# A change to a kernel

A Trainium2 kernel in Tile. Each change is traced through the code before it is run; then its result is given, and at the end why.

## The inputs

From the reference program:

~~~python
D_MODEL = 1024
BATCH = 1
SEQ = 1024
DEPTH = 1
N_META = 16
GRID_W = 64
HEAD_DIM = 64
BLOCK = 128
A_HEADS = 4
B_HEADS = 8
NA_ROWS_MAX = 8
NA_COLS = 16
C_HEADS = 8
C_KV_HEADS = 2
WINDOW = 128
T5_BUCKETS = 32
T5_MAX_DIST = 128
D_FF = 2816
N_BRANCH = 3
BRANCH_W = 512
A_COLS = 3 * A_HEADS * 2 * HEAD_DIM
B_COLS = 3 * B_HEADS * HEAD_DIM
C_COLS = (C_HEADS + 2 * C_KV_HEADS) * HEAD_DIM
IN_COLS = A_COLS + B_COLS + C_COLS
EPS = 1e-6
NEG = -1e30
kernel_name = "hybrid_gated_diff_natten_swa_encoder"
_drawn_inputs = setup_inputs
def setup_inputs(seed: int = 0) -> dict:
    key = jax.random.key(seed)
    ks = jax.random.split(key, 24)
    f32 = jnp.float32
    D = D_MODEL
    def nrm(k, shape, scale):
        return jax.random.normal(k, shape, f32) * scale
    def gain(k, shape):
        return 1.0 + 0.05 * jax.random.normal(k, shape, f32)
    return {
        "x": nrm(ks[0], (BATCH, SEQ, D), 1.0),
        "meta_tokens": nrm(ks[1], (N_META, D), 1.0),
        "t5_table": nrm(ks[2], (T5_BUCKETS, A_HEADS + C_HEADS), 0.5),
        "norm_ffn1": gain(ks[3], (DEPTH, D)),
        "w_ffn1_in": nrm(ks[4], (DEPTH, D, 2 * D_FF), D ** -0.5),
        "w_ffn1_out": nrm(ks[5], (DEPTH, D_FF, D), D_FF ** -0.5),
        "norm_mix": gain(ks[6], (DEPTH, D)),
        "w_in": nrm(ks[7], (DEPTH, D, IN_COLS), D ** -0.5),
        "lambda_q1": nrm(ks[8], (DEPTH, HEAD_DIM), 0.1),
        "lambda_k1": nrm(ks[9], (DEPTH, HEAD_DIM), 0.1),
        "lambda_q2": nrm(ks[10], (DEPTH, HEAD_DIM), 0.1),
        "lambda_k2": nrm(ks[11], (DEPTH, HEAD_DIM), 0.1),
        "subln_gain": gain(ks[12], (DEPTH, 2 * HEAD_DIM)),
        "natten_rpb": nrm(ks[13], (DEPTH, B_HEADS, 2 * NA_ROWS_MAX - 1, 2 * NA_COLS - 1), 0.5),
        "sink_logits": nrm(ks[14], (DEPTH, C_HEADS), 0.5),
        "w_branch": nrm(ks[15], (DEPTH, N_BRANCH, BRANCH_W, D), BRANCH_W ** -0.5),
        "w_gate": nrm(ks[16], (DEPTH, N_BRANCH, D, D), D ** -0.5),
        "w_out": nrm(ks[17], (DEPTH, D, D), D ** -0.5),
        "norm_ffn2": gain(ks[18], (DEPTH, D)),
        "w_ffn2_in": nrm(ks[19], (DEPTH, D, 2 * D_FF), D ** -0.5),
        "w_ffn2_out": nrm(ks[20], (DEPTH, D_FF, D), D_FF ** -0.5),
        "final_norm": gain(ks[21], (D,)),
    }
def setup_inputs(seed=0):
    import zlib
    import numpy as np
    out = dict(_drawn_inputs(seed))
    spreads = {}
    factors = {'lambda_k1': 8.0,
     'lambda_q2': 8.0,
     'subln_gain': 3.041,
     'sink_logits': 72.43,
     'norm_ffn2': 3.164}
    for name, (base, spread) in spreads.items():
        noise = np.random.default_rng([zlib.crc32(name.encode()), seed]).standard_normal(out[name].shape)
        drawn = base * np.exp(spread * noise) if base else spread * noise
        out[name] = __import__('jax').numpy.asarray(drawn.astype(out[name].dtype))
    for name, factor in factors.items():
        out[name] = (out[name] * factor).astype(out[name].dtype)
    return out
~~~

## The kernel

This version passes the check below. Parts that the changes do not touch are left out, as marked.

~~~python
import math
from contextlib import ExitStack
import concourse.bass as bass
import concourse.tile as tile
from concourse import mybir
from concourse.masks import make_identity
from concourse._compat import with_exitstack
F32 = mybir.dt.float32
F32R = mybir.dt.float32r
AF = mybir.ActivationFunctionType
ALU = mybir.AluOpType
P = 128
D = 1024
S = 1024
NM = 16
NT = S + NM
KT = D // P
DFF = 2816
NHT = DFF // P
EPS = 1e-6
BIG = 1e30
REL_A = 2064
REL_C = 512
REL_M = 160
NVEC = REL_A + REL_C + REL_M
WB = 128
W1 = NT // 4
W2 = S // 4
SLOT = (0, 1, 3, 4, 5, 6, 2)
class Trunk:
    def __init__(self, ctx, tc, a):
        self.ctx, self.tc, self.nc, self.a = ctx, tc, tc.nc, a
        self.rr = 0
    def setup(self):
        nc, tc, ctx, a = self.nc, self.tc, self.ctx, self.a
        self.cp = ctx.enter_context(tc.tile_pool(name="cp", bufs=1))
        self.pp = ctx.enter_context(tc.tile_pool(name="pp", bufs=1, space=bass.MemoryType.PSUM))
        self.dr = ctx.enter_context(tc.tile_pool(name="dr", bufs=1, space=bass.MemoryType.DRAM))
        cp = self.cp
        self.ident = cp.tile([P, P], F32, name="ident")
        make_identity(nc, self.ident)
        self.ones = cp.tile([P, P], F32, name="ones")
        nc.vector.memset(self.ones, 1.0)
        self.o1024 = cp.tile([P, 2], F32, name="o1024")
# ... lines 45 to 52 stand in the diff
        nc.vector.memset(self.zero16, 0.0)
        self.onec = cp.tile([P, NM], F32, name="onec")
        nc.vector.memset(self.onec, 1.0)
        self.R = cp.tile([P, NT], F32, name="R")
        self.gT = cp.tile([P, 25], F32, name="gT")
        self.g08 = cp.tile([P, 1], F32, name="g08")
        self.lamc = cp.tile([P, 2], F32, name="lamc")
        self.nsink = cp.tile([P, 8], F32, name="nsink")
        self.t15 = cp.tile([P, 8], F32, name="t15")
        self.h1d = self.dr.tile([KT, P, S], F32, name="h1d")
        self.h2t = self.dr.tile([8, P, D], F32, name="h2t")
        self.opd = self.dr.tile([3, 2, 7, P, 4 * W1], F32, name="opd")
        self.actd = self.dr.tile([NHT, P, S], F32, name="actd")
        self.optd = self.dr.tile([3, 2, 7, P, 1024], F32, name="optd")
        self.yd = self.dr.tile([12, P, S], F32, name="yd")
        self.gd = self.dr.tile([3 * KT, P, S], F32, name="gd")
        self.vecd = self.dr.tile([12, NVEC], F32, name="vecd")
        self.repA = self.dr.tile([P, 4 * REL_A], F32, name="repA")
        self.repC = self.dr.tile([P, 8 * (REL_C + REL_M)], F32, name="repC")
        self.rpbd = self.dr.tile([120, WB], F32, name="rpbd")
        self.repB = self.dr.tile([64, 120 * WB], F32, name="repB")
    BANKS = {"d": 1, "s": 3, "t": 3, "o": 1}
    DT = "stdstost"
    def ps(self, tag):
        return self.pp.tile([P, 512], F32, tag="ps_" + tag, name="ps_" + tag, bufs=self.BANKS[tag])
    def psd(self):
        tag = self.DT[self.rr % len(self.DT)]
        self.rr += 1
        return self.ps(tag)
    def copy_r(self, out, in_, scale=1.0):
        self.nc.scalar.activation(out, in_, AF.Copy, scale=scale)
# ... lines 84 to 88 left out
    def wcols(self, w, col, sub=None, raw=None):
        nc, wp = self.nc, self.wp
        if raw is None:
            raw = wp.tile([P, D], F32, tag="wr", name="wr", bufs=1)
# ... lines 93 to 96 left out
        H, L = (self.up.tile([P, 512], F32R, tag=tag, name=tag, bufs=4) for tag in ("wH", "wL"))
# ... lines 98 to 101 left out
    def dense(self, ps, W, XH, XL, c0, n, nk=KT):
        mm = self.nc.tensor.matmul
        order = self.KORD if nk == KT else range(nk)
        for i, k in enumerate(order):
            H, L = W[k // 4]
            ks = slice(k % 4 * P, (k % 4 + 1) * P)
            mm(ps[:, :n], H[:, ks], XH[k][:, c0:c0 + n], start=(i == 0), stop=False)
            mm(ps[:, :n], H[:, ks], XL[k][:, c0:c0 + n], start=False, stop=False)
            mm(ps[:, :n], L[:, ks], XH[k][:, c0:c0 + n], start=False, stop=(i == nk - 1))
    pre = {}
    def ahead(self, W, col, chunks, tags):
        for (c0, n), tag in zip(chunks, tags):
            self.pre[col, c0] = ps = self.ps(tag)
            self.dense(ps, W, self.uh, self.ul, c0, n)
    def proj(self, box, col, c0, n):
        ps = self.pre.pop((col, c0), None)
        if ps is None:
            ps = self.dps()
            self.dense(ps, box["W"], self.uh, self.ul, c0, n)
        return ps
    def wfirst(self, col):
        W = self.W0.pop(col, None)
        return self.wcols(self.w_in, col, self.sub_pool) if W is None else W
    def new_u(self):
        self.uh = [self.up.tile([P, NT], F32R, tag=f"uh{k}", name=f"uh{k}") for k in range(KT)]
        self.ul = [self.up.tile([P, NT], F32R, tag=f"ul{k}", name=f"ul{k}") for k in range(KT)]
    def split_u(self, k, h, gcol, c0, n):
        g = self.gT[:, gcol + k:gcol + k + 1]
        self.nc.scalar.activation(self.uh[k][:, c0:c0 + n], h, AF.Copy, scale=g)
# ... lines 131 to 137 stand in the diff
            grp = [blocks[i]]
            while i + len(grp) < len(blocks) and len(grp) < 3 and blocks[i + len(grp)][2] == P and grp[0][2] == P:
                grp.append(blocks[i + len(grp)])
            n = grp[0][2]
            w = n * len(grp)
# ... lines 143 to 160 stand in the diff
        while i < len(blocks):
            b, n = blocks[i][0], blocks[i][2]
            k = 1
            while i + k < len(blocks) and blocks[i + k][2] == n:
                k += 1
            cs = slice(b, b + k)
# ... lines 167 to 175 stand in the diff
        for i, n in enumerate(("norm_ffn1", "norm_mix", "norm_ffn2")):
            nc.scalar.dma_start(out=cs[8 * i:8 * i + 8], in_=a[n][0].rearrange("(k p) -> k p", p=P))
        nc.scalar.dma_start(out=cs[24:25], in_=a["subln_gain"])
        pg = self.psd()
        nc.tensor.transpose(pg[:, :25], cs[:25, :], self.ident[:25, :25])
        nc.vector.tensor_copy(self.gT, pg[:, :25])
        nc.vector.tensor_scalar_mul(self.g08, pg[:, 24:25], 1.0 - 0.2)
    def load_x(self, pool, hT, blocks):
        nc, a = self.nc, self.a
        for b, c0, n in blocks:
            p1, th, tl = self.slot_tags(pool, 1, 6 if b == 8 else b % 7)
            xt = p1.tile([P, D], F32, tag=tl, name="xt")
            src = a["meta_tokens"] if b == 8 else a["x"][0, b * P:(b + 1) * P, :]
            nc.sync.dma_start(out=xt[:n], in_=src)
            for kq in range(2):
                ps = self.psd()
                for k in range(4):
                    nc.tensor.transpose(ps[:, k * n:(k + 1) * n], xt[:n, (4 * kq + k) * P:(4 * kq + k + 1) * P],
                                        self.ident[:n, :n])
                src = ps[:, :4 * n].rearrange("p (k c) -> p k c", c=n)
                dst = hT[:, 4 * kq:4 * kq + 4, c0:c0 + n]
                if kq or 4 <= b < 8:
                    nc.scalar.copy(dst, src)
                else:
                    nc.vector.tensor_copy(dst, src)
            sq = p1.tile([P, D], F32, tag=th, name="sq0")
            st = pool.tile([P, 2], F32, tag="st", name="st", bufs=4)
            nc.scalar.activation(sq[:n], xt[:n], AF.Square, accum_out=st[:n, 0:1])
            nc.vector.tensor_scalar(out=st[:n, 0:1], in0=st[:n, 0:1], scalar1=1.0 / D, scalar2=EPS,
                                    op0=ALU.mult, op1=ALU.add)
            nc.gpsimd.tensor_tensor(out=st[:n, 1:2], in0=st[:n, 0:1], in1=self.mhalf[:n, 0:1], op=ALU.pow)
            self.rstd_rows(st, [(1, c0, n)], pool)
    BW = 384
    def bias_steps(self, pool):
        nc, a = self.nc, self.a
        def lam():
            lt = pool.tile([P, 4, 64], F32, tag="lt", name="lt")
            for i, n in enumerate(("lambda_q1", "lambda_k1", "lambda_q2", "lambda_k2")):
                nc.gpsimd.dma_start(out=lt[:, i, :], in_=a[n].broadcast_to([P, 64]))
            ls = pool.tile([P, 2], F32, tag="st", name="ls", bufs=4)
            for i in range(2):
                nc.vector.tensor_tensor_reduce(out=lt[:, 2 * i, :], in0=lt[:, 2 * i, :], in1=lt[:, 2 * i + 1, :],
                                               scale=1.0, scalar=0.0, op0=ALU.mult, op1=ALU.add,
                                               accum_out=ls[:, i:i + 1])
            le = pool.tile([P, 2], F32, tag="st", name="le", bufs=4)
            nc.scalar.activation(le, ls, AF.Exp)
# ... lines 222 to 252 left out
        def rpb():
            rt = pool.tile([120, WB], F32, tag="lt", name="rt")
            nc.vector.memset(rt, 0.0)
            nc.gpsimd.dma_start(out=rt[:, 48:79], in_=a["natten_rpb"][0].rearrange("h r c -> (h r) c"))
            nc.vector.tensor_scalar_mul(rt, rt, -1.0)
            nc.gpsimd.dma_start(out=self.rpbd, in_=rt)
# ... lines 259 to 262 left out
    def skew(self, rep, rows, row_w, off, dims):
        src = rep[0:1, 0:1]
        return bass.AP(tensor=src.tensor, offset=src.offset + off, ap=[[row_w - 1, rows]] + [list(d) for d in dims])
    def slot_tags(self, pool, b, i):
        z = self.zmap(b, i)
        if z is None:
# ... lines 269 to 280 left out
    def build_b(self, pool, bt, w, blk, h, gcol, c0, tags):
# ... lines 282 to 289 left out
        for q, t in ((0, b11), (1, b12), (3, b22), (2, b21)):
            hs = slice((q % 2) * w, (q % 2) * w + w)
            rs = slice(c0 + hs.start, c0 + hs.stop)
            for kk in range(4):
                k = kk + 4 * (q // 2)
                nc.vector.scalar_tensor_tensor(
                    out=t[:, kk * w:(kk + 1) * w], in0=h[:, k, hs], scalar=self.gT[:, gcol + k:gcol + k + 1],
                    in1=self.R[:, rs], op0=ALU.mult, op1=ALU.mult)
# ... lines 298 to 301 left out
        t2, t3, t4 = b11, b12, b21
        tt(out=t1, in0=b12, in1=b11, op=ALU.subtract)
        tt(out=t2, in0=b22, in1=t1, op=ALU.subtract)
        tt(out=t3, in0=b22, in1=b12, op=ALU.subtract)
        tt(out=t4, in0=t2, in1=b21, op=ALU.subtract)
        for i, src in ((2, t2), (3, t3), (4, t1), (6, b22), (5, t4)):
# ... lines 308 to 320 left out
    def station(self, pool, srcs, nk=4):
        nc = self.nc
        n = nk * P
        ra = self.up.tile([P, D], F32, tag="wr", name="ra")
        rb = pool.tile([P, D], F32, tag="wr2", name="rb")
        a11, a12, a21, a22 = raw = [r[:, o:o + n] for r in (ra, rb) for o in (0, 512)]
        for t, src in zip(raw, srcs):
            nc.sync.dma_start(out=t.rearrange("p (k c) -> p k c", c=P), in_=src)
        s1 = pool.tile([P, 512], F32, tag="s1", name="s1")[:, :n]
        s2 = pool.tile([P, 512], F32, tag="s2", name="s2")[:, :n]
        tt = nc.gpsimd.tensor_tensor
        def mats(i):
            if i == 0:
                tt(out=s1, in0=a21, in1=a22, op=ALU.add)
                tt(out=s2, in0=s1, in1=a11, op=ALU.subtract)
                tt(out=a21, in0=a11, in1=a21, op=ALU.subtract)
            src = (a11, a12, s2, a21, s1, a22, s2)[i]
            W = self.wsplit(src)
            if i == 2:
                tt(out=s2, in0=a12, in1=s2, op=ALU.subtract)
            return W
        return mats
    def products(self, mats, bts, w, nk, evac, after=None):
        mm = self.nc.tensor.matmul
        for i in range(7):
            H, L = mats(i)
            for b, bt in bts:
# ... lines 348 to 350 left out
                ps = self.psd()[:, :w]
                for x, (ks, (bH, bL), cs) in enumerate(sl):
                    mm(ps, H[:, ks], bH[:, cs], start=(x == 0), stop=False)
                    mm(ps, H[:, ks], bL[:, cs], start=False, stop=False)
                for x, (ks, (bH, bL), cs) in enumerate(sl):
                    mm(ps, L[:, ks], bH[:, cs], start=False, stop=(x == nk - 1))
                evac(b, i, ps)
            if after is not None:
                after(i)
    def vadd(self, out, a, b, op=ALU.add):
        self.nc.vector.tensor_tensor(out=out, in0=a, in1=b, op=op)
    def ffn_in(self, pool, w_in, bt, w, second, emit, after):
        nc = self.nc
        units = [(0, (0,)), (1, (0,)), (0, (1,)), (1, (1,))] + [(j, (0, 1)) for j in range(2, NHT)]
        for x, (j, blks) in enumerate(units):
# ... lines 366 to 395 left out
    def ffn_out(self, bt, w, srcs, build, groups, scratch, cview, done):
        nks = (4, 4, 3)
        for c, nk in enumerate(nks):
# ... lines 399 to 435 left out
    def ffn1(self, hT):
# ... lines 437 to 439 left out
        with tc.tile_pool(name="f1", bufs=1, reuse_waits="tile") as pool:
# ... lines 441 to 443 left out
            self.load_x(pool, hT, [(8, 0, NM)] + [(b, NM + P * b, P) for b in range(4)])
            self.build_b(pool, bt, w, 0, hT[:, :, 0:2 * w], 0, 0, ("oA0", "oT0", "e0"))
            acts = {}
            nxt = [[None] * 7, [None] * 7]
            def second():
                self.load_x(pool, hT, [(b, NM + P * b, P) for b in range(4, 8)])
                self.build_b(pool, bt, w, 1, hT[:, :, 2 * w:4 * w], 0, 2 * w, ("oA1", "oT1", "e1"))
            side = self.bias_steps(pool)
            def emit(j, b, g, u):
# ... lines 453 to 458 left out
                nc.vector.scalar_tensor_tensor(out=o[:, q:q + 2, :].rearrange("p i w -> p (i w)"), in0=g, scalar=0.5,
                                               in1=u, op0=ALU.mult, op1=ALU.mult)
                if j % 2 == 0:
                    return
                t = pool.tile([P, 4, w], F32, tag=f"oT{b}", name="tsum")
                self.tsums([t[:, i, :] for i in range(4)], *(o[:, i, :] for i in range(4)))
                c, kk = j // 8, (j // 2) % 4
                dst = self.opd[c, b][:, :, kk * w:(kk + 1) * w].rearrange("s p w -> p s w")
                nc.sync.dma_start(out=dst[:, 0, :], in_=o[:, 0, :])
                nc.sync.dma_start(out=dst[:, 1:3, :], in_=o[:, 2:4, :])
                nc.sync.dma_start(out=dst[:, 3:7, :], in_=t)
            def build(c, b, i, nk):
                return self.load_b(pool, b, i, w, self.opd[c, b, SLOT[i], :, :nk * w], nk)
            def after(i):
                for b in range(2):
                    nxt[b][i] = build(0, b, i, 4)
            self.ffn_in(pool, a["w_ffn1_in"][0], bt, w, second, emit, after)
            def srcs(c, n, nk):
                rows = w1o[8 * c * P:(8 * c + 2 * nk) * P, :].rearrange("(k i p) d -> i p k d", i=2, p=P)
                return [rows[i, :, :, m * P:(m + 1) * P] for m in (n, n + 4) for i in range(2)]
            ssum = pool.tile([P, NT], F32, tag="oA1", name="ssum")
            def square(m):
                if m == 0:
                    nc.scalar.activation(ssum, hT[:, m, :], AF.Square)
                    return
                sq = pool.tile([P, NT], F32, tag=f"oT{m // 4}", name="sq")
                nc.scalar.activation(sq, hT[:, m, :], AF.Square)
                (nc.vector if m % 4 == 3 else nc.gpsimd).tensor_add(ssum, ssum, sq)
            def done(n, b, i):
                if i == 6 and b and n < 3:
                    for m in (n, n + 4):
# ... lines 490 to 495 stand in the diff
            wv, wk = [self.wcols(self.w_in, c) for c in (1024, 512)]
            self.W0 = {1024: wv, 512: wk}
# ... lines 498 to 514 stand in the diff
    QCH = [(NM, 512), (NM + 512, 512)]
    VCH = [(0, 272), (272, 256), (528, 256), (784, 256)]
    def q_steps(self, col, box):
        nc, mp = self.nc, self.mp
        def step(i, c0, n):
            def f():
                if i == 0:
                    box["W"] = self.wcols(self.w_in, col, self.sub_pool)
                    box["q"] = mp.tile([P, 2, S], F32R, tag="q", name="q", bufs=2)
                T = box["q"]
                ps = self.proj(box, col, c0, n)
                t = mp.tile([P, 512], F32, tag="t", name="t", bufs=2)
                nc.vector.scalar_tensor_tensor(out=t, in0=ps, scalar=-0.125, in1=self.R[:, c0:c0 + n],
                                               op0=ALU.mult, op1=ALU.mult)
                cs = slice(c0 - NM, c0 - NM + n)
                self.copy_r(T[0:64, 0, cs], t[0:64])
                self.copy_r(T[64:128, 1, cs], t[64:128])
                self.sub(T[64:128, 0, cs], t[0:64], T[0:64, 0, cs].bitcast(F32))
                self.sub(T[0:64, 1, cs], t[64:128], T[64:128, 1, cs].bitcast(F32))
            return f
        return [step(i, c0, n) for i, (c0, n) in enumerate(self.QCH)]
    def k_steps(self, col, box, kind):
        nc, mp = self.nc, self.mp
        width = 1136 if kind == "C" else NT
        def step(i, c0, n):
            def f():
                if i == 0:
                    box["W"] = self.wfirst(col)
# ... lines 543 to 550 left out
                nc.vector.tensor_mul(t[:, :n], ps[:, :n], self.R[:, c0:c0 + n])
                if kind == "A":
                    pieces = [(t[:, :n], lambda z: z[:, c0:c0 + n])]
                elif kind == "B":
                    if i == 0:
                        pieces = [(t[:, 0:16], lambda z: z[:, 512:528]), (t[:, 16:272], lambda z: z[:, 0:256])]
                    else:
                        d0 = c0 - NM if i == 1 else c0
                        pieces = [(t[:, :n], lambda z: z[:, d0:d0 + n])]
                else:
                    off = 16 if i == 0 else 0
                    pieces = []
                    for b in (2 * i, 2 * i + 1):
                        pieces.append((t[:, off:off + P], lambda z, b=b: z[:, 144 * b:144 * b + P]))
                        off += P
                    if i == 0:
                        pieces.append((t[:, None, 0:16].broadcast_to([P, 7, 16]),
# ... lines 568 to 582 left out
        return [step(i, c0, n) for i, (c0, n) in enumerate(self.VCH)]
    def v_steps(self, col, box, kind):
        nc, mp = self.nc, self.mp
# ... lines 586 to 600 left out
        def step(i, c0, n):
            def f():
                if i == 0:
                    box["W"] = self.wfirst(col)
                    box["v"] = mp.tile([P, 9, 2 * P], F32R, tag="v", name="v", bufs=2)
                    if kind == "B":
                        box["vs"] = mp.tile([P, 4, 2 * P], F32R, tag="vs", name="vs", bufs=2)
                        box["mv"] = mp.tile([P, NM], F32, tag="mv", name="mv", bufs=1)
# ... lines 609 to 612 left out
                if kind == "B" and i >= 2:
                    nc.vector.tensor_mul(t[:, :n], ps[:, :n], self.R[:, c0:c0 + n])
                    tv = t[:, 256:416].rearrange("p (b c) -> p b c", c=80)
                    nc.vector.tensor_copy(tv[:, :, 0:64], t[:, :256].rearrange("p (b c) -> p b c", c=P)[:, :, 0:64])
                    nc.vector.tensor_copy(tv[:, :, 64:80], box["mv"][:, None, :].broadcast_to([P, 2, NM]))
# ... lines 618 to 625 left out
                nc.vector.tensor_mul(t[:, :n], ps[:, :n], self.R[:, c0:c0 + n])
                if kind == "B" and i == 0:
                    nc.vector.tensor_copy(box["mv"], t[:, 0:NM])
# ... lines 629 to 632 left out
                if i == 0:
                    pm = self.ps("t")
                    nc.tensor.transpose(pm[:NM, 0:P], t[:, 0:NM], self.ident)
                    split(v, pm, slice(8, 9), slice(0, NM), 1)
            return f
        return [step(i, c0, n) for i, (c0, n) in enumerate(self.VCH)]
    def gate_steps(self, br, n, box):
        nc, mp = self.nc, self.mp
        def step(i, c0, w):
            def f():
# ... lines 643 to 647 left out
                nc.vector.tensor_mul(t, ps, self.R[:, c0:c0 + w])
                nc.sync.dma_start(out=self.gd[br * KT + n, :, c0 - NM:c0 - NM + w], in_=t)
            return f
        return [step(i, c0, w) for i, (c0, w) in enumerate(self.QCH)]
    def scores(self, ps, q, s, qs, kh, kl, ks, n, koff=0):
# ... lines 653 to 656 left out
    def ttr(self, out, ps, bias, init, acc):
        self.nc.vector.tensor_tensor_reduce(out=out, in0=ps, in1=bias, scale=1.0, scalar=init, op0=ALU.add,
                                            op1=ALU.min, accum_out=acc)
    def cells(self, lst, rows, n):
        nc, mp = self.nc, self.mp
        pt = self.ps("t")
        for i, src in enumerate(lst):
            nc.tensor.transpose(pt[:rows, i * P:(i + 1) * P], src, self.ident)
# ... lines 665 to 667 left out
        self.copy_r(pH[:rows, :w], pt[:rows, :w])
        self.sub(pL[:rows, :w], pt[:rows, :w], pH[:rows, :w].bitcast(F32))
# ... lines 670 to 676 left out
    def unit_a(self, h):
        nc, mp = self.nc, self.mp
# ... lines 679 to 690 left out
        def smax(g, qi):
            def f():
# ... lines 693 to 697 left out
                for s in range(2):
                    e = mp.tile([P, NT], F32, tag="s", name="s", bufs=5)
                    for ci, (c0, n) in enumerate(((0, 348), (348, 348), (696, 344))):
# ... lines 701 to 703 left out
                        m = 3 * s + ci
                        self.ttr(e[:, c0:c0 + n], ps[:, :n], st["tb"][:, o:o + n],
                                 3e38 if ci == 0 else mx[:, m - 1:m], mx[:, m:m + 1])
                    nc.scalar.activation(e, e, AF.Exp, bias=mx[:, 3 * s + 2:3 * s + 3], scale=-1.0,
                                         accum_out=z[:, s:s + 1])
                    E.append(e)
# ... lines 710 to 713 left out
                nc.vector.scalar_tensor_tensor(out=E[0], in0=E[0], scalar=c[:, 0:1], in1=E[1],
                                               op0=ALU.mult, op1=ALU.add)
                st[qi] = E[0]
            return f
        def av(g, b):
            def f():
                v = bv["v"]
                if b == -1:
                    st["o"] = self.ps("o")
                    lst = [st[qi][:, 0:NM] for qi in range(2)]
                    rows = NM
                else:
                    lst = [st[qi][:, NM + (b + t) * P:NM + (b + t + 1) * P] for t in range(2) for qi in range(2)]
                    rows = P
                pH, pL = self.cells(lst, rows, len(lst))
                o = st["o"]
                def acc():
                    for t in range(len(lst) // 2):
                        kt = 8 if b == -1 else b + t
                        cs = slice(256 * t, 256 * t + 256)
                        first, last = b == -1, b == 6 and t == 1
                        mm = nc.tensor.matmul
                        mm(o[:, :256], v[:rows, kt, 0:P], pH[:rows, cs], start=first, stop=False)
                        mm(o[:, :256], v[:rows, kt, 0:P], pL[:rows, cs], start=False, stop=False)
                        mm(o[:, :256], v[:rows, kt, P:2 * P], pH[:rows, cs], start=False, stop=last)
                self.defer(acc)
            return f
        def norm(g):
            def f():
                self.defer(None)
                o = st["o"]
                sq = mp.tile([P, 256], F32, tag="sq", name="sq", bufs=2)
                nc.scalar.activation(sq, o[:, :256], AF.Square)
# ... lines 747 to 760 stand in the diff
            return f
        for g in range(4):
            if g % 2 == 0:
                steps.append(table(4 if g == 0 else 0))
            steps += [smax(g, 0), smax(g, 1)]
            steps += [av(g, b) for b in (-1, 0, 2, 4, 6)]
            steps.append(norm(g))
        return proj, steps
    def unit_b(self, t):
        nc, mp = self.nc, self.mp
        bq, bk, bv = {}, {}, {}
        proj = (self.v_steps(2560 + t * P, bv, "B") + self.k_steps(2048 + t * P, bk, "B")
                + self.q_steps(1536 + t * P, bq))
        steps = []
        st = {}
        def pos(b):
            return P * b + (NM if b >= 4 else 0)
        def table(s):
            def f():
                h = 2 * t + s
                tb = mp.tile([P, 1600], F32, tag="tb", name="tb", bufs=2)
                f3 = tb[:, :1024].rearrange("p (r y) -> p r y", y=64)
                base = h * 15 * WB + 63
                nc.sync.dma_start(out=f3[0:64, 0:15, :], in_=self.skew(
                    self.repB, 64, 120 * WB, base, [[WB, 15], [1, 64]]))
                nc.sync.dma_start(out=f3[64:128, 1:16, :], in_=self.skew(
                    self.repB, 64, 120 * WB, base, [[WB, 15], [1, 64]]))
                nc.gpsimd.memset(f3[0:64, 15:16, :], BIG)
                nc.gpsimd.memset(f3[64:128, 0:1, :], BIG)
                nc.gpsimd.tensor_tensor(out=f3, in0=f3, in1=self.cmask[:, None, :].broadcast_to([P, 16, 64]),
                                        op=ALU.add)
# ... lines 792 to 796 left out
        def smax(s, rp):
            def f():
                q, kh, kl = bq["q"], bk["kh"], bk["kl"]
                tb = st["tb"]
                if 2 <= rp <= 5:
                    sb = rp - 2
                    p0, nl = pos(sb), 512 - P * sb
                    segs = [(0, nl, 0, tb[:, 1024:1024 + nl]), (nl, NM, 576, self.zero16),
                            (nl + NM, 576 - nl, nl, tb[:, 1024 + nl:1600])]
                    width, cut = 592, (256, 384, 256, 336)[sb]
                elif rp < 2:
                    L = 7 - 2 * rp
                    p0, width, cut = 0, 528, 264
                    segs = [(0, 512, 0, tb[:, L * 64:L * 64 + 512]), (512, NM, 512, self.zero16)]
                else:
                    L = 15 - 2 * rp
                    p0, width, cut = 512, 528, 264
                    segs = [(0, NM, 512, self.zero16), (NM, 512, 0, tb[:, L * 64:L * 64 + 512])]
# ... lines 815 to 818 left out
                for b0, b1 in ((0, cut), (cut, width)):
                    ps = self.ps("s")
                    self.scores(ps, q, s, slice(rp * P, (rp + 1) * P), kh[:, s, :], kl, p0 + b0, b1 - b0)
                    for so, sn, dst, bias in segs:
                        lo, hi = max(so, b0), min(so + sn, b1)
                        if lo >= hi:
                            continue
                        self.ttr(e[:, dst + lo - so:dst + hi - so], ps[:, lo - b0:hi - b0],
                                 bias[:, lo - so:hi - so], 3e38 if np_ == 0 else mx[:, np_ - 1:np_],
                                 mx[:, np_:np_ + 1])
                        np_ += 1
                nc.scalar.activation(e[:, :width], e[:, :width], AF.Exp, bias=mx[:, np_ - 1:np_], scale=-1.0,
# ... lines 831 to 835 left out
        def av(s, g, part):
            def f():
# ... lines 838 to 848 left out
                if g in (0, 3):
# ... lines 850 to 858 left out
                    else:
                        pH, pL = self.cells([e[:, 512:528] for e in (e0, e1)], NM, 2)
                        acc(v[:NM, 8, vc], pH[:NM, :256], pL[:NM, :256], None, full, False, True)
# ... lines 862 to 880 left out
        def fin(s, g):
            def f():
                o = st["o"]
                r, x = slice(64 * s, 64 * s + 64), slice(64 - 64 * s, 128 - 64 * s)
                tmp = mp.tile([P, 256], F32, tag="sq", name="tmp", bufs=2)
# ... lines 886 to 890 left out
        for s in range(2):
            steps.append(table(s))
            for g in range(4):
                steps += [smax(s, 2 * g), smax(s, 2 * g + 1)]
                steps += [av(s, g, part) for part in range(3)]
                steps.append(fin(s, g))
        return proj, steps
    def unit_c(self, t, shared):
        nc, mp = self.nc, self.mp
# ... lines 900 to 909 left out
        def table():
            tb0 = mp.tile([P, 1600], F32, tag="tb", name="tb", bufs=2)
            tb = tb0[:, :1376].rearrange("p (h c) -> p h c", c=688)
            for i in range(2):
                h = 2 * t + i
                b = h * w
                for d0, n, off in ((0, P, b + 128), (144, P, b + 256), (288, P, b + 384),
                                   (416, P, b + 256), (544, NM, b + REL_C + 144), (560, P, b + 384)):
                    nc.sync.dma_start(out=tb[:, i, d0:d0 + n], in_=self.skew(self.repC, P, 8 * w, off, [[1, n]]))
                nc.gpsimd.tensor_scalar_mul(tb[:, i, P:P + NM], self.onec, self.t15[:, h:h + 1])
                nc.gpsimd.memset(tb[:, i, 272:288], BIG)
            st["tb"] = tb
        def smax(j):
            def f():
# ... lines 924 to 930 left out
                for i in range(2):
# ... lines 932 to 935 left out
                    nc.scalar.activation(e[:, i, :n], e[:, i, :n], AF.Exp, bias=mx[:, i:i + 1], scale=-1.0,
# ... lines 937 to 939 left out
                nc.scalar.activation(mx[:, 4:6], mx[:, 2:4], AF.Exp)
# ... lines 941 to 946 left out
        def av(j):
            def f():
# ... lines 949 to 952 left out
                blocks = [(b, 144 * (b - max(j - 1, 0))) for b in range(max(j - 1, 0), min(j + 1, 7) + 1)]
                groups = [blocks[0:2], blocks[2:3]] if len(blocks) == 3 else [blocks]
                first = True
                for grp in groups:
                    pH, pL = self.cells([e[:, i, c:c + P] for _, c in grp for i in range(2)], P, 0)
                    for x, (b, _) in enumerate(grp):
                        cs = slice(256 * x, 256 * x + 256)
                        mm(o[:, :256], v[:, b, vc], pH[:, cs], start=first, stop=False)
                        mm(o[:, :256], v[:, b, vc], pL[:, cs], start=False, stop=False)
                        first = False
                pH, pL = self.cells([e[:, i, P:P + NM] for i in range(2)], NM, 0)
                mm(o[:, :256], v[:NM, 8, vc], pH[:NM, :256], start=False, stop=False)
                mm(o[:, :256], v[:NM, 8, vc], pL[:NM, :256], start=False, stop=True)
                tmp = mp.tile([P, 256], F32, tag="sq", name="tmp", bufs=2)
                nc.scalar.copy(tmp[0:64], o[64:128, :256])
                if j % 2 == 0:
                    st["y"] = mp.tile([P, 256], F32, tag="y", name="y", bufs=2)
                y = st["y"]
                ys = slice(P * (j % 2), P * (j % 2) + P)
                nc.vector.tensor_add(y[0:64, ys], o[0:64, 0:128], tmp[0:64, 0:128])
                nc.vector.tensor_add(y[64:128, ys], o[0:64, 128:256], tmp[0:64, 128:256])
                if j % 2:
                    nc.sync.dma_start(out=self.yd[8 + t, :, P * (j - 1):P * (j + 1)], in_=y)
            return f
        steps.append(table)
        for j in range(8):
            steps += [smax(j), av(j)]
        return proj, steps
    def mixer(self):
        nc, a, tc = self.nc, self.a, self.tc
        with tc.tile_pool(name="mp", bufs=1, reuse_waits="tile") as mp:
# ... lines 984 to 990 stand in the diff
            self.dps = self.psd
            for f in units[0][0]:
                f()
            self.dps = lambda: self.ps("d")
            gates = [self.gate_steps(i // KT, i % KT, {}) for i in range(3 * KT)]
            gi = 0
            for i, (_, steps) in enumerate(units):
                fill = list(units[i + 1][0]) if i + 1 < len(units) else []
                for _ in range(self.GATES[i]):
                    fill += gates[gi]
                    gi += 1
                if i + 1 == len(units):
                    fill += [self.branch1_load] + self.branch0_steps()
                done = 0
                for k, f in enumerate(steps):
                    f()
                    want = (k + 1) * len(fill) // len(steps)
                    while done < want:
                        fill[done]()
                        done += 1
            self.W1 = self.wbranch(1, 0)
            self.merge()
    def load_y(self, i, H, L):
        raw = L[:, :S].bitcast(F32)
        self.nc.sync.dma_start(out=raw, in_=self.yd[i])
        self.copy_r(H[:, :S], raw)
        self.sub(L[:, :S], raw, H[:, :S].bitcast(F32))
    def wbranch(self, br, n):
        nc = self.nc
        raw = self.wp.tile([P, 512], F32, tag="wr", name="wr", bufs=1)
# ... lines 1021 to 1023 left out
    def branch0_steps(self):
        up = self.up
        box = {}
        self.mg = []
        def step(n, ci):
            def f():
                if n == 0 and ci == 0:
# ... lines 1031 to 1034 left out
                if ci == 0:
                    box["W"] = self.wbranch(0, n)
                    if n < 7:
                        self.mg.append(up.tile([P, S], F32, tag=f"ul{n}", name=f"mg{n}"))
                    else:
                        self.mg.append(self.mp.tile([P, S], F32, tag="s", name=f"mg{n}", bufs=5))
                ps = self.ps("dt"[ci])
                self.dense(ps, box["W"], box["H"], box["L"], 512 * ci, 512, nk=4)
                self.nc.scalar.copy(self.mg[n][:, 512 * ci:512 * ci + 512], ps)
            return f
        return [step(n, ci) for n in range(KT) for ci in range(2)]
    def branch1_load(self):
        mp = self.mp
# ... lines 1048 to 1056 left out
        mp = self.mp
# ... lines 1058 to 1065 left out
    def merge(self):
        nc, tc, mp = self.nc, self.tc, self.mp
        mg = self.mg
        tc.keep_in_program_order(nc.scalar.preload_act_table_set("sigmoid_and_others"))
# ... lines 1070 to 1074 left out
        for br in (1, 2):
            yH, yL = self.y1 if br == 1 else self.branch2_load()
            for n in range(KT):
# ... lines 1078 to 1081 left out
                W = self.W1 if br == 1 and n == 0 else self.wbranch(br, n)
                for ci in range(2):
                    cs = slice(512 * ci, 512 * ci + 512)
                    pb = self.psd()
                    self.dense(pb, W, yH, yL, 512 * ci, 512, nk=4)
# ... lines 1087 to 1090 left out
        for n in range(KT):
            self.ul.append(self.up.tile([P, NT], F32R, tag=f"ul{(n + 7) % 8}", name=f"ul{n}"))
        cols = [(n, 0, S) for n in range(6)] + [(n, 512 * ci, 512) for ci in range(2) for n in range(6, KT)]
        for n, c0, w in cols:
            cs = slice(c0, c0 + w)
            self.copy_r(self.uh[n][:, cs], mg[n][:, cs])
            self.sub(self.ul[n][:, cs], mg[n][:, cs], self.uh[n][:, cs].bitcast(F32))
    def out_proj(self, pool, hp, hT):
        nc, a = self.nc, self.a
        mh, ml = self.uh, self.ul
        ssum = None
        for ci in range(2):
            cs = slice(512 * ci, 512 * ci + 512)
            prev, ssum = ssum, (hp if ci else pool).tile([P, 512], F32, tag="ssum" if ci else "bh06", name="ssum")
            for n in range(KT):
                W = self.wcols(a["w_out"][0], n * P, raw=pool.tile([P, D], F32, tag="wr2", name="rb") if n % 2 else None)
                res = pool.tile([P, 512], F32, tag=("oA1", "e1")[n % 2], name="res")
                nc.sync.dma_start(out=res, in_=self.h1d[n][:, cs])
                ps = self.psd()
                self.dense(ps, W, mh, ml, 512 * ci, 512)
                nc.vector.tensor_add(hT[:, n, cs], ps, res)
                if n == 0:
                    nc.scalar.activation(ssum, hT[:, n, cs], AF.Square)
                else:
                    sq = pool.tile([P, 512], F32, tag="oT1", name="sq")
                    nc.scalar.activation(sq, hT[:, n, cs], AF.Square)
                    nc.vector.tensor_add(ssum, ssum, sq)
                if ci and n == 0:
                    self.token_half(pool, hT, prev, 0)
# ... lines 1120 to 1126 stand in the diff
        pt = self.ps("t")
        for i in range(4):
            nc.tensor.transpose(pt[:, i * P:(i + 1) * P], hT[:, n, (4 * ci + i) * P:(4 * ci + i + 1) * P], self.ident)
        nc.scalar.copy(tt, pt.rearrange("p (i c) -> p i c", c=P))
        nc.scalar.dma_start(out=self.h2t[4 * ci:4 * ci + 4, :, n * P:(n + 1) * P].rearrange("i p c -> p i c"), in_=tt)
    def ffn2(self, hp):
        nc, a, tc = self.nc, self.a, self.tc
        w = W2
        w2o = a["w_ffn2_out"][0]
        with tc.tile_pool(name="f2", bufs=1, reuse_waits="tile") as pool:
            hT = hp.tile([P, KT, S], F32, tag="h", name="h2T")
            ssum = self.out_proj(pool, hp, hT)
            bt = [[None] * 7, [None] * 7]
            self.zmap = lambda b, i: i if b else 7 if i == 4 else None
            self.build_b(pool, bt, w, 0, hT[:, :, 0:512], 16, NM, ("oA0", "oT0", "e0"))
            nxt = [[None] * 7, [None] * 7]
            def second():
                self.token_half(pool, hT, ssum, 1)
                self.build_b(pool, bt, w, 1, hT[:, :, 512:1024], 16, NM + 512, ("oA1", "oT1", "e1"))
            acts, wos = {}, {}
            side = [(n, ci) for ci in range(2) for n in range(KT)]
            def emit(j, b, g, u):
                if j > 2 and b == 0 and side:
                    self.token_major(pool, hT, *side.pop(0), "oA1")
                o = acts[b] = pool.tile([P, 512], F32, tag="oA0", name="act")
                nc.vector.scalar_tensor_tensor(out=o, in0=g, scalar=0.5, in1=u, op0=ALU.mult, op1=ALU.mult)
                nc.sync.dma_start(out=self.actd[j, :, 512 * b:512 * b + 512], in_=o)
                jj = 2 * (j // 2)
                if j % 2 == 0:
                    wos[b] = pool.tile([P, 4, w], F32, tag=("oT0", "oT1")[b], name="wo")
# ... lines 1157 to 1175 left out
            hacc = hp.tile([P, 8, D], F32, tag="h", name="hacc")
            for i in range(8):
                nc.sync.dma_start(out=hacc[:, i, :], in_=self.h2t[i])
            fn = pool.tile([P, D], F32, tag="oA0", name="fn")
            nc.gpsimd.dma_start(out=fn, in_=a["final_norm"].rearrange("(o d) -> o d", o=1).broadcast_to([P, D]))
            def srcs(c, n, nk):
                rows = self.actd[8 * c:8 * c + 2 * nk].rearrange("(k i) p t -> i p k t", i=2)
                return [rows[i, :, :, m * P:(m + 1) * P] for m in (n, n + 4) for i in range(2)]
            fst = {}
            def done(n, b, i):
# ... lines 1186 to 1189 left out
                first = i in (1, 4)
                if first:
                    fst[m] = pool.tile([P, 4], F32, tag="fst", name="fst", bufs=4)
                st = fst[m]
                sq = pool.tile([P, 512], F32, tag="oT1", name="fsq")
                nc.scalar.activation(sq, hacc[:, m, 512 * q:512 * q + 512], AF.Square, accum_out=st[:, q:q + 1])
                if first:
                    return
                nc.vector.tensor_add(st[:, 2:3], st[:, 0:1], st[:, 1:2])
                nc.vector.tensor_scalar(out=st[:, 2:3], in0=st[:, 2:3], scalar1=1.0 / D, scalar2=EPS,
                                        op0=ALU.mult, op1=ALU.add)
                nc.gpsimd.tensor_tensor(out=st[:, 3:4], in0=st[:, 2:3], in1=self.mhalf[:, 0:1], op=ALU.pow)
                for hh in range(2):
                    cs = slice(512 * hh, 512 * hh + 512)
                    h = hacc[:, m, cs]
                    nc.vector.scalar_tensor_tensor(out=h, in0=h, scalar=st[:, 3:4], in1=fn[:, cs],
                                                   op0=ALU.mult, op1=ALU.mult)
                    nc.sync.dma_start(out=a["out"][0, m * P:(m + 1) * P, cs], in_=h)
            self.pool = pool
            self.ffn_out(nxt, 512, srcs, build, lambda bt: [(0, bt)],
                         lambda b: [pool.tile([P, 512], F32, tag=t, name="ev") for t in ("e0", "e1", "oT0")],
                         lambda n, r, b, q: hacc[:, n + 4 * r, 512 * q:512 * q + 512], done)
    def run(self):
# ... lines 1213 to 1215 left out
        self.up = self.wp = self.ctx.enter_context(tc.tile_pool(name="up", bufs=1, reuse_waits="tile"))
        with tc.tile_pool(name="h1", bufs=1, side="right", reuse_waits="tile") as hp:
            self.ffn1(hp.tile([P, KT, NT], F32, tag="h", name="hT"))
        self.mixer()
        hp = self.ctx.enter_context(tc.tile_pool(name="h2", bufs=1, side="right", reuse_waits="tile"))
# ... lines 1221 to 1250 left out
def kernel(**inputs):
# ... lines 1252 to 1265 left out
    for i, (shape, dtype) in enumerate(_OUTS):
# ... lines 1267 to 1272 left out
~~~

## The check

Each version is built for the chip and then run in the instruction-level simulator with its race detector on. The run must end, and the outputs must be finite and agree with the reference within bounds. A version can fail by a data race, a semaphore race, a deadlock, NaN or inf, wrong values, a read of memory that it has not written, or a refusal by the build. The simulator fills memory that was never written with NaN and refuses most reads of bytes that still belong to an earlier tile. Tile gives a tile its slot at its first write; tiles of one tag take their slots in the order in which the code first writes them, while other ready work may be reordered; a deadlock over slots is found when the kernel is built.

## Change 1, to the kernel above

~~~diff
--- before.py
+++ after.py
@@ -45,8 +45,10 @@
         nc.vector.memset(self.o1024, 1.0 / D)
         self.epsc = cp.tile([P, 1], F32, name="epsc")
         nc.vector.memset(self.epsc, EPS)
-        self.epsp = cp.tile([P, 1], F32, name="epsp")
-        nc.vector.memset(self.epsp, EPS * P)
+        self.epsp = {}
+        for n in (P, D):
+            self.epsp[n] = cp.tile([P, 1], F32, name="epsp")
+            nc.vector.memset(self.epsp[n], EPS * n)
         self.mhalf = cp.tile([P, 16], F32, name="mhalf")
         nc.vector.memset(self.mhalf, -0.5)
         self.zero16 = cp.tile([P, NM], F32, name="zero16")
@@ -131,7 +133,7 @@
         self.nc.vector.scalar_tensor_tensor(
             out=self.ul[k][:, c0:c0 + n], in0=h, scalar=g, in1=self.uh[k][:, c0:c0 + n].bitcast(F32),
             op0=ALU.mult, op1=ALU.subtract)
-    def rstd_rows(self, r, blocks, pool, tag=None):
+    def rstd_rows(self, r, blocks, pool):
         nc = self.nc
         i = 0
         while i < len(blocks):
@@ -143,18 +145,17 @@
             dg = pool.tile([P, w], F32, tag="dg" if w <= P else "lt", name="dg", bufs=2 if w <= P else 1)
             for q, (b, c0, _) in enumerate(grp):
                 nc.vector.tensor_scalar_mul(dg[:n, q * n:(q + 1) * n], self.ident[:n, :n], r[:n, b:b + 1])
-            ps = self.ps(tag) if tag else self.psd()
+            ps = self.psd()
             nc.tensor.matmul(ps[:, :w], self.ones[:n, :], dg[:n, :w], start=True, stop=True)
             c0 = grp[0][1]
             nc.scalar.copy(self.R[:, c0:c0 + w], ps[:, :w])
             i += len(grp)
-    def stats_from_rows(self, rows, pool, blocks, base, tag=None, between=None):
+    def stats_from_rows(self, ssum, pool, blocks, base):
         nc = self.nc
-        ps = self.ps(tag) if tag else self.psd()
+        ps = self.psd()
         for b, c0, n in blocks:
-            for i, t in enumerate(rows):
-                nc.tensor.matmul(ps[:n, 2 * b:2 * b + 2], t[:, c0 - base:c0 - base + n], self.o1024,
-                                 start=(i == 0), stop=(i == len(rows) - 1))
+            nc.tensor.matmul(ps[:n, 2 * b:2 * b + 2], ssum[:, c0 - base:c0 - base + n], self.o1024,
+                             start=True, stop=True)
         v = pool.tile([P, 16], F32, tag="stv", name="stv")
         r = pool.tile([P, 16], F32, tag="str", name="str")
         i = 0
@@ -167,9 +168,15 @@
             nc.vector.tensor_scalar_add(v[:n, cs], ps[:n, 2 * b:2 * b + 2 * k:2], EPS)
             nc.gpsimd.tensor_tensor(out=r[:n, cs], in0=v[:n, cs], in1=self.mhalf[:n, 0:k], op=ALU.pow)
             i += k
-        if between is not None:
-            between()
-        self.rstd_rows(r, blocks, pool, tag)
+        self.rstd_rows(r, blocks, pool)
+    def rsqrt(self, r, t, ps, n):
+        nc = self.nc
+        nc.scalar.activation(r, ps, AF.Ln, bias=self.epsc, scale=1.0 / n)
+        nc.scalar.activation(r, r, AF.Exp, scale=-0.5)
+        nc.scalar.activation(t, r, AF.Square)
+        nc.vector.scalar_tensor_tensor(out=t, in0=ps, scalar=self.epsp[n], in1=t, op0=ALU.add, op1=ALU.mult)
+        nc.vector.tensor_scalar(out=t, in0=t, scalar1=-0.5 / n, scalar2=1.5, op0=ALU.mult, op1=ALU.add)
+        nc.vector.tensor_mul(r, r, t)
     def load_gains(self, pool):
         nc, a = self.nc, self.a
         cs = pool.tile([32, P], F32, tag="dg", name="cs", bufs=2)
@@ -490,6 +497,7 @@
                         nc.sync.dma_start(out=self.h1d[m], in_=hT[:, m, NM:NT])
                         square(m)
             self.pool = pool
+            tc.keep_in_program_order(nc.scalar.preload_act_table_set("natural_log_exp_and_others"))
             self.ffn_out(nxt, w, srcs, build, lambda bt: [(b, [bt[b]]) for b in range(2)],
                          lambda b: pool.tile([P, 3, w], F32, tag=f"e{b}", name="ev").rearrange("p q w -> q p w"),
                          lambda n, r, b, q: hT[:, n + 4 * r, (2 * b + q) * w:(2 * b + q + 1) * w], done)
@@ -498,17 +506,24 @@
             self.new_u()
             for k in self.KORD[:6]:
                 self.split_u(k, hT[:, k, :], 8, 0, NT)
-            last = []
-            for k, tag in ((3, "oT0"), (7, "oT1")):
+            chunks = [(0, 272), (272, 512), (784, 256)]
+            sums = [(self.ps("t"), c0, n) for c0, n in chunks]
+            def add_up(t, first, last):
+                for ps, c0, n in sums:
+                    nc.tensor.matmul(ps[:, :n], self.ones, t[:, c0:c0 + n], start=first, stop=last)
+            add_up(ssum, True, False)
+            for k, tag in ((7, "oT1"), (3, "oT0")):
                 for c0, n in ((0, 272), (272, NT - 272)):
                     self.split_u(k, hT[:, k, c0:c0 + n], 8, c0, n)
                     if c0 == 0:
                         sq = pool.tile([P, NT], F32, tag=tag, name="sq")
                         nc.scalar.activation(sq, hT[:, k, :], AF.Square)
-                        last.append(sq)
-            self.ahead(wv, 1024, self.VCH[:1], "sss")
-            self.stats_from_rows([ssum] + last, pool, [(b, NM + P * b, P) for b in range(8)] + [(8, 0, NM)], 0, "t",
-                                 lambda: self.ahead(wv, 1024, self.VCH[1:], "so" if 1 == 2 else "sso"))
+                if k == 3:
+                    self.ahead(wv, 1024, self.VCH[:2], "sss")
+                add_up(sq, False, k == 3)
+            for (ps, c0, n), tag in zip(sums, ("s1", "s2", "s1")):
+                self.rsqrt(self.R[:, c0:c0 + n], pool.tile([P, 512], F32, tag=tag, name="rt")[:, :n], ps[:, :n], D)
+            self.ahead(wv, 1024, self.VCH[2:], "ssso"[2:])
             self.ahead(wk, 512, self.VCH[:1], "d")
             for k in (3, 7):
                 nc.sync.dma_start(out=self.h1d[k], in_=hT[:, k, NM:NT])
@@ -747,14 +762,7 @@
                 pm = self.ps("t")
                 nc.tensor.matmul(pm[:, :256], self.ones, sq, start=True, stop=True)
                 r = mp.tile([P, 256], F32, tag="y", name="rs", bufs=2)
-                nc.scalar.activation(r, pm[:, :256], AF.Ln, bias=self.epsc, scale=1.0 / P)
-                nc.scalar.activation(r, r, AF.Exp, scale=-0.5)
-                t2 = mp.tile([P, 256], F32, tag="sq", name="t2", bufs=2)
-                nc.scalar.activation(t2, r, AF.Square)
-                nc.vector.scalar_tensor_tensor(out=t2, in0=pm[:, :256], scalar=self.epsp, in1=t2,
-                                               op0=ALU.add, op1=ALU.mult)
-                nc.vector.tensor_scalar(out=t2, in0=t2, scalar1=-0.5 / P, scalar2=1.5, op0=ALU.mult, op1=ALU.add)
-                nc.vector.tensor_mul(r, r, t2)
+                self.rsqrt(r, mp.tile([P, 256], F32, tag="sq", name="t2", bufs=2), pm[:, :256], P)
                 nc.vector.scalar_tensor_tensor(out=r, in0=o[:, :256], scalar=self.g08, in1=r,
                                                op0=ALU.mult, op1=ALU.mult)
                 nc.sync.dma_start(out=self.yd[h, :, 256 * g:256 * g + 256], in_=r)
@@ -984,7 +992,6 @@
             self.mp = mp
             self.cmask = mp.tile([P, 64], F32, tag="cm", name="cmask")
             nc.sync.dma_start(out=self.cmask, in_=a["colmask"])
-            tc.keep_in_program_order(nc.scalar.preload_act_table_set("natural_log_exp_and_others"))
             shared = ({}, {})
             units = [self.unit_a(h) for h in range(4)] + [self.unit_b(t) for t in range(4)] + \
                     [self.unit_c(t, shared) for t in range(4)]
@@ -1120,7 +1127,7 @@
         return ssum
     def token_half(self, pool, hT, ssum, ci):
         nc = self.nc
-        self.stats_from_rows([ssum], pool, [(b, NM + 512 * ci + P * b, P) for b in range(4)], NM + 512 * ci)
+        self.stats_from_rows(ssum, pool, [(b, NM + 512 * ci + P * b, P) for b in range(4)], NM + 512 * ci)
     def token_major(self, pool, hT, n, ci, tag):
         nc = self.nc
         tt = pool.tile([P, 4, P], F32, tag=tag, name="tt")
~~~

### Trace

1. Hunks, in order.
 - setup: the single `epsp` tile becomes a dict of two [P,1] tiles, made in a loop from pool `cp` (bufs=1), each `name="epsp"` with no `tag`.
 - rstd_rows and stats_from_rows: they lose `tag` and `between`, and take one `ssum`.
 - New `rsqrt(r, t, ps, n)`.
 - ffn1: the table preload moves ahead of `ffn_out`. Three `ps_t` banks hold column sums, `ahead` is split differently, and R is written by `rsqrt` with scratch tags s1, s2, s1.
 - norm in unit_a: calls `rsqrt` with n = P.
 - mixer: its preload is removed.
 - token_half: passes `ssum` bare.

2. PSUM in ffn1. `sums = [(self.ps("t"), c0, n) ...]` makes three `ps_t` tiles, and BANKS gives t three. Chunks are 0..272, 272..784 and 784..1040, so they cover NT = 1040, and the widest is 512 fp32, one 2 KiB bank. Each bank holds one group: start at ssum, neither flag at k=7, stop at k=3. Could another group's start clear it? The Trainium skill's PSUM page says that a start clears the whole bank over the quadrants written. Here each tile has its own bank, and the matmuls of `ahead` between them go to `ps_s` tiles. This closes.

3. `ahead` tags. `self.VCH[:2]` zipped with "sss" takes s, s for 0..272 and 272..528. Later `self.VCH[2:]` with `"ssso"[2:]` = "so" takes s for 528..784 and o for 784..1040. `VCH[:1]` of wk takes d. That is three s, one o and one d, against BANKS of 3, 1 and 1. The first user of any of these in the mixer is `proj`, which pops the stored tile. No t tile is requested before `rsqrt` reads the sums, and after those reads the three t banks are released. No PSUM cycle is seen.

4. Data of the early `ahead`. It is written at k == 3, the second trip, after both halves of `split_u` for 7 and for 3. `dense` reads uh and ul of all eight k. KORD is not printed, but the old code used `KORD[:6]` with the same pair (3, 7) left over, and the diff keeps this. The two squares use oT1 for k=7 and oT0 for k=3, each a distinct tag as before. This closes.

5. Arithmetic of `rsqrt`, n = 1024. ps is the sum of squares over all partitions and k, replicated by `ones`. r = exp(-0.5 ln(ps/1024 + 1e-6)). t = (ps + 1024·1e-6)·r², then t·(-0.5/1024) + 1.5, then r·t: one Newton step for (mean + eps)^-0.5. Chunk widths match: R[:, c0:c0+n], a [P,512] tile cut to n, ps[:, :n]. `scalar=self.epsp[n]` has keys P = 128 and D = 1024, and both calls pass one of them. One PSUM input per vector instruction, with t and the scalar in SBUF, is legal. The scratch sequence s1, s2, s1 makes the third tile wait for the first chunk's last multiply. Values are right.

6. Activation tables. Ln and Exp now run in ffn1, after the preload placed before `ffn_out`. Between them the printed code uses Square and Copy. The skill's ScalarE page names relu, copy, identity and abs as filler in every set, and says a back-end pass puts a load before every activation that needs one. Removing the preload in the mixer leaves the same set wanted. No fault is seen.

7. stats_from_rows. The remaining caller is token_half with base NM + 512·ci. One matmul per block has start and stop both True, writing ps[:, 2b:2b+2] with b from 0 to 3. The single-row list did the same. `rstd_rows` without `tag` uses `psd`, as it did for these callers. Closed.

8. Now the `epsp` loop. Trip one, n = 128: `self.epsp[n] = cp.tile([P, 1], F32, name="epsp")`, then a memset to 1.28e-4. Trip two, n = 1024: the same call, then a memset to 1.024e-3. Pool `cp` is `bufs=1`, and neither call passes `tag` or `bufs`. Which tag do they get? By default the tag comes from the name, and tiles made in a loop share it. The given name is the same in the two trips, so if it sets the default, they land in one tag. That tag has one slot. The other `cp` tiles printed have different names, so the passing version never met this.

9. Lifetimes under that one slot. Tile epsp[128] takes the slot at its memset. The memset of epsp[1024] is the second tile's first write, so it needs the first tile released, and a release depends on every accessor of the tile. Who accesses epsp[128]? The printed reader is norm(g) in unit_a: `self.rsqrt(r, ..., pm[:, :256], P)`, for g = 0..3 and h = 0..3, with the last at h = 3, g = 3. So the second memset must wait for the sixteenth norm in the mixer.

10. What does that norm need? It reads `o`, accumulated by av from v and E. v comes from v_steps through `nc.vector.tensor_mul(t[:, :n], ps[:, :n], self.R[:, c0:c0 + n])`. That R is written at the end of ffn1 by `self.rsqrt(self.R[:, c0:c0 + n], ..., D)`, whose vector instruction has `scalar=self.epsp[n]` with n = 1024. It reads the second tile, so it waits on the second memset. The circle: memset epsp[1024] waits for release of epsp[128], which waits for norm(3), for v, for R, for the read of epsp[1024], for memset epsp[1024].

11. Can reordering break it? Other ready work can move past the memset, but every edge in the circle is a data or slot edge. Swapping the two tiles' slot order is not open either, because tiles of one tag are first written in code order. The circle holds on every schedule. It is no stale-read case, since the second write is not allowed over a live tile. The value 1.28e-4 is therefore never overwritten and no wrong number is reached.

12. Weighing. Banks, values, tables and scratch tags close. The one finding is the shared default tag for two constants with overlapping lives in a bufs=1 pool. It is certain if the default tag follows the name, and it would be met while the build hands out slots. The remaining doubt is whether this pool gives untagged tiles separate slots, in which case nothing else found would stop the version. Forecast: a slot deadlock reported by the build.

Verdict before the run: it deadlocks (chance of passing: 6 in 100).

### Result

The version deadlocked.

~~~text
DeadlockException: Deadlock detected!
Tile epsp_76 (needed by I-77, InstMemset from kernel.py::51) is waiting for a slot of tag 'epsp' (without tag= or offset=, a tile's tag is its name) of pool 'cp' (bufs=1); all of that tag's slots are held by epsp_74.
Tile rt_9360 (needed by I-9363, InstActivation from kernel.py::176) is waiting for a slot of tag 's1' of pool 'f1' (bufs=1); all of that tag's slots are held by rt_9346.
Tile ps_s_9492 (needed by I-9493, InstMatmult from kernel.py::110) is waiting for a slot of tag 'ps_s' (without tag= or offset=, a tile's tag is its name) of pool 'pp' (bufs=3); all of that tag's slots are held by ps_s_9293, ps_s_9318, ps_s_9367.
Tile ps_d_9554 (needed by I-9555, InstMatmult from kernel.py::110) is waiting for a slot of tag 'ps_d' (without tag= or offset=, a tile's tag is its name) of pool 'pp' (bufs=1); all of that tag's slots are held by ps_d_9417.
Tile wr_10022 (needed by I-10023, InstDMACopy from kernel.py::95) is waiting for a slot of tag 'wr' (without tag= or offset=, a tile's tag is its name) of pool 'up' (bufs=1); all of that tag's slots are held by wr_9728.
Tile wH_9730 (needed by I-9732, InstActivation from kernel.py::85) is waiting for a slot of tag 'wH' (without tag= or offset=, a tile's tag is its name) of pool 'up' (bufs=4); all of that tag's slots are held by wH_9236, wH_9240, wH_9589, wH_9593.
If the tiles on a line above must be live at the same time, raise bufs= for their tag or give some of them another tag.
  line 1276, in kernel: with _tile.TileContext(nc, schedule_with_timeline_sim=True) as tc:
~~~

## Trying a fix

Steps 8 to 11 found this fault. The message's epsp_76, blocked at the InstMemset of kernel.py::51, is the D tile; epsp_74, holding the one slot of tag 'epsp' in pool 'cp' (bufs=1), is the P tile. The waits on s1, ps_s, ps_d, wr and wH follow from it. Each constant needs its own tag.

~~~diff
--- before.py
+++ after.py
@@ -48,5 +48,5 @@
         self.epsp = {}
         for n in (P, D):
-            self.epsp[n] = cp.tile([P, 1], F32, name="epsp")
+            self.epsp[n] = cp.tile([P, 1], F32, name=f"epsp{n}")
             nc.vector.memset(self.epsp[n], EPS * n)
         self.mhalf = cp.tile([P, 16], F32, name="mhalf")
~~~

The names epsp128 and epsp1024 give two default tags with one slot each, so the second memset waits for nothing and the circle of the trace is gone. Space in 'cp' grows by one small tile. The rest rests on steps 2 to 7: the PSUM banks, the s1 and s2 scratch and the Newton step close there, but a second fault could have hidden behind this early deadlock, for instance in left-out users of s1, s2 or ps_t. Chance of passing: 85 in 100.

The patched version was refused by the build.

~~~text
ValueError: Not enough space for pool "mp" with 117.25 kb per partition, max_allocated=0 in MemoryType.SB. There was 117.21875 kb per partition left
  Pool allocated at kernel.py:991
  line 1277, in kernel: trunk_kernel(tc, args)
~~~

### A second try, on top of the first

The run shows the first patch short on space. The message refuses pool "mp", allocated at kernel.py:991: it needs 117.25 kb per partition and 117.21875 kb is left. The gap is 0.03125 kb, 32 bytes. An SBUF tile is padded to 32 bytes per partition, so the second tag, for epsp1024, cost 32 bytes for a 4-byte constant. Pool cp stays open while mp is allocated, and one epsp slot there would leave exactly 117.25 kb. The change's loop asks for two live tiles where the old code had one. The repair tried keeps both constants in one padded slot: a [P, 2] tile holds 8 bytes. Its two columns serve as the [P, 1] scalars, and rsqrt stays as written. Shrinking another tile would not mend this cause.

~~~diff
--- before.py
+++ after.py
@@ -46,7 +46,8 @@
         self.epsc = cp.tile([P, 1], F32, name="epsc")
         nc.vector.memset(self.epsc, EPS)
+        epsp = cp.tile([P, 2], F32, name="epsp")
         self.epsp = {}
-        for n in (P, D):
-            self.epsp[n] = cp.tile([P, 1], F32, name=f"epsp{n}")
+        for i, n in enumerate((P, D)):
+            self.epsp[n] = epsp[:, i:i + 1]
             nc.vector.memset(self.epsp[n], EPS * n)
         self.mhalf = cp.tile([P, 16], F32, name="mhalf")
~~~

One tile of tag epsp is allocated and both columns are filled in setup, so no memset waits for a slot. Pool cp gives back 32 bytes, and 117.25 kb is then exactly what mp asks for. A column slice as scalar is what gT and mx already supply. The remaining risk is a slot deadlock or race in ffn1's new order: the refusal came before slots were handed out. Chance of passing: 88 in 100.

The patched version passed the check.

The build accepted the patched version and its outputs agreed; it was not run on a chip. The patch cures the fault: two columns of one tile leave no second slot to wait for. It adds no order beyond that and gives up no part of the change. Try 1's "Each constant needs its own tag" is false: the patched version keeps both in one tile of one tag. Try 2's "Shrinking another tile would not mend this cause" is too strong: the refusal was over 32 bytes per partition, and the same 32 bytes saved elsewhere in `cp` or `mp` would have met it. That the waits "follow from it" can be read in print for `s1`, whose third scratch tile waits for the first chunk's read of the D constant; for `ps_s`, `ps_d`, `wr` and `wH` it leaned on left-out lines.

## Why change 1 failed

The rule comes from the message and step 9: the tag of a tile without `tag=` or `offset=` is its name, and in a `bufs=1` pool one such name means one slot unless its tiles pass their own `bufs=`, held until every accessor is done. The passing kernel had a single `epsp` tile, and `stats_from_rows` wrote R without reading it.

The second rule is about space: SBUF must still hold pool `mp` while `cp` is open, and a tile costs its padded size. The old single tile took the same padded space as the two-column one.

On a chip. The build stops while the instructions are being ordered, so no program exists and nothing reaches a chip.

The trace in hindsight. Steps 8 to 10 decided it: one default tag for both constants, the release of the first tied to the norms, and R tied to the second. Recounted: 4 heads times 4 groups give sixteen norms, the chunks 272, 512 and 256 sum to 1040, and the constants are 1.28e-4 and 1.024e-3.

The first message settles what step 8 left open, name or variable, and the doubt in step 12 about separate slots for untagged tiles. Step 4 rested on the unprinted `KORD`, and step 6 on unprinted lines between the preload and the norm; the patched version passed with both parts of the change in place. No step weighed the space that a second tile in `cp` takes, which the first try's run brought out.

To carry over. When a single constant tile in a `bufs=1` pool becomes several made in a loop, check that each has its own name or tag, or is a column of one tile, or that `bufs` for their tag covers all that live at once, and whether the first tile's last reader depends on anything computed from the second. Where tiles are added, count their padded bytes against the space that later pools need.
